# A change to a kernel

A Trainium2 kernel in Tile for eight cores. Each change is traced through the code before it is run; then its result is given, and at the end why.

## The inputs

From the reference program:

~~~python
D_MODEL = 1024
BATCH = 1
SEQ = 256
DEPTH = 2
N_MIXERS = 2
ATT_HEADS = 16
ATT_HEAD_DIM = D_MODEL // ATT_HEADS
MOBA_BLOCK = 256
MOBA_TOPK = 3
MOBA_Q_CHUNK = 64
RET_HEADS = 4
RET_KEY_DIM = D_MODEL // RET_HEADS
RET_VAL_DIM = 2 * RET_KEY_DIM
RET_CHUNK = 128
FFN_DIM = 2816
CONV_WIDTH = 3
LN_EPS = 1e-5
GN_EPS = 1e-5
DEEPNORM_ALPHA = (2.0 * DEPTH) ** 0.25
DEEPNORM_BETA = (8.0 * DEPTH) ** -0.25
N_ATT_LAYERS = (DEPTH + 1) // 2
N_RET_LAYERS = DEPTH // 2
NEG_INF = -1e30
kernel_name = "moba_retnet_interleaved_deepnorm_convffn"
_drawn_inputs = setup_float32
def setup_float32(seed: int = 0) -> dict:
    key = jax.random.key(0)
    ks = jax.random.split(key, 16)
    f32 = jnp.float32
    D, F = D_MODEL, FFN_DIM
    ret_in = 2 * RET_HEADS * RET_KEY_DIM + 2 * RET_HEADS * RET_VAL_DIM
    ret_v = RET_HEADS * RET_VAL_DIM
    def nrm(k, shape, fan_in, scale=1.0):
        return jax.random.normal(k, shape, f32) * (fan_in ** -0.5) * scale
    return {
        "x": jax.random.normal(ks[0], (BATCH, SEQ, D), f32),
        "att_w_in": nrm(ks[1], (N_ATT_LAYERS, D, 3 * D), D),
        "att_w_out": nrm(ks[2], (N_ATT_LAYERS, D, D), D, DEEPNORM_BETA),
        "ret_w_in": nrm(ks[3], (N_RET_LAYERS, D, ret_in), D),
        "ret_w_out": nrm(ks[4], (N_RET_LAYERS, ret_v, D), ret_v, DEEPNORM_BETA),
        "ret_gn_g": 1.0 + 0.02 * jax.random.normal(ks[5], (N_RET_LAYERS, ret_v), f32),
        "ret_gn_b": 0.02 * jax.random.normal(ks[6], (N_RET_LAYERS, ret_v), f32),
        "mix_ln_g": 1.0 + 0.02 * jax.random.normal(ks[7], (DEPTH, D), f32),
        "mix_ln_b": 0.02 * jax.random.normal(ks[8], (DEPTH, D), f32),
        "ffn_ln_g": 1.0 + 0.02 * jax.random.normal(ks[9], (DEPTH, D), f32),
        "ffn_ln_b": 0.02 * jax.random.normal(ks[10], (DEPTH, D), f32),
        "ffn_w_up": nrm(ks[11], (DEPTH, D, 2 * F), D),
        "ffn_conv_w": nrm(ks[12], (DEPTH, CONV_WIDTH, 2 * F), CONV_WIDTH),
        "ffn_conv_b": 0.02 * jax.random.normal(ks[13], (DEPTH, 2 * F), f32),
        "ffn_w_down": nrm(ks[14], (DEPTH, F, D), F, DEEPNORM_BETA),
    }
def setup_float32(seed=0):
    import zlib
    import numpy as np
    out = dict(_drawn_inputs(seed))
    spreads = {}
    factors = {'ret_gn_g': 8.0, 'ret_gn_b': 8.0, 'ffn_conv_b': 5.871}
    for name, (base, spread) in spreads.items():
        noise = np.random.default_rng([zlib.crc32(name.encode()), seed]).standard_normal(out[name].shape)
        drawn = base * np.exp(spread * noise) if base else spread * noise
        out[name] = __import__('jax').numpy.asarray(drawn.astype(out[name].dtype))
    for name, factor in factors.items():
        out[name] = (out[name] * factor).astype(out[name].dtype)
    return out
def setup_inputs():
    return {k: jnp.asarray(v).astype(jnp.bfloat16) for k, v in setup_float32(0).items()}
~~~

## The kernel

This version passes the check below. Parts that the changes do not touch are left out, as marked.

~~~python
import ml_dtypes
import numpy as np
from concourse import mybir
import concourse.bass as bass
from concourse.masks import make_identity
A = mybir.AluOpType
AF = mybir.ActivationFunctionType
AX = mybir.AxisListType
BF = mybir.dt.bfloat16
F32 = mybir.dt.float32
ALPHA = 4.0 ** 0.25
# ... lines 12 to 18 stand in the diff
    t = np.zeros((8, 128, 272), np.float32)
    for c in range(8):
        h = c // 2
        t[c, :, c] = 1.0
        t[c, :, 8 + 2 * h : 10 + 2 * h] = 1.0
# ... lines 24 to 38 left out
def kernel(tc, ins, outs):
    nc = tc.nc
    out = outs[0]
    V, S, G, T = nc.vector, nc.scalar, nc.gpsimd, nc.tensor
# ... lines 43 to 45 left out
    with (
        tc.sbuf_pool(name="cst", bufs=1) as P,
        tc.sbuf_pool(name="tmp", bufs=1) as W,
        tc.psum_pool(name="pmm", bufs=1) as PM,
        tc.psum_pool(name="psm", bufs=1) as PS,
    ):
        xn = P.tile([128, 2, 1024], BF, name="xn")
        xo = P.tile([128, 2, 128], BF, name="xo")
# ... lines 54 to 60 stand in the diff
        kb = P.tile([128, 2, 256], BF, name="kb")
        tri = P.tile([128, 128], BF, name="tri")
        one3 = P.tile([128, 1], BF, name="one3")
        oner = P.tile([128, 128], BF, name="oner")
        rows = P.tile([128, 128], BF, name="rows")
        gbrow = P.tile([128, 1024], BF, name="gbrow")
        idb = P.tile([128, 128], BF, name="idb")
        idf = P.tile([128, 128], F32, name="idf")
        exps = P.tile([128, 2], F32, name="exps")
        vT = P.tile([128, 128], BF, name="vT")
        vTf = P.tile([128, 128], F32, name="vTf")
# ... lines 72 to 75 left out
        def follow(ins_, dep):
            tc.add_manual_dep(
                ins_.ins, dep.ins.name,
# ... lines 79 to 81 left out
        def D(out, in_):
# ... lines 83 to 85 left out
            bulk.append(ins_)
            return ins_
        make_identity(nc, idb[:])
        G.memset(tri[:], 0.0)
        G.affine_select(out=tri[:], in_=tri[:], compare_op=A.is_ge, fill=-1e30, base=0, pattern=[[-1, 128]], channel_multiplier=1)
        x2 = ins["x"][0].rearrange("(h p) d -> h p d", p=128)
        wi = ins["att_w_in"][0].rearrange("(k p) (s c) -> s p k c", p=128, s=3)
# ... lines 93 to 110 left out
        for nm in ("mix_ln_g", "mix_ln_b", "ffn_ln_g", "ffn_ln_b"):
            D2(out=rows[r : r + 16, :], in_=ins[nm].rearrange("l (k c) -> (l k) c", c=128))
# ... lines 113 to 126 left out
        for nm in ("ret_gn_g", "ret_gn_b"):
            nc.sync.dma_start(out=rows[r : r + 2, :], in_=ins[nm][0, bass.ds(pid * 256, 256)].rearrange("(t c) -> t c", c=128))
# ... lines 129 to 140 left out
        D(out=xo[:], in_=ins["x"][0].rearrange("(h p) d -> p h d", p=128)[:, :, bass.ds(pid * 128, 128)])
        wo = ins["att_w_out"][0].rearrange("(k p) c -> p k c", p=128)
# ... lines 143 to 149 left out
            V.memset(cn[:, j, 1:2], -1.0 / n)
        def load_ffn(i):
            wu = ins["ffn_w_up"][i].rearrange("(k p) f -> p k f", p=128)
            ls = []
            for s in range(2):
# ... lines 155 to 163 stand in the diff
        late = load_ffn(0)
        for s, off in enumerate((hd * 256, hd * 256 + 1024, pid * 256 + 4096, pid * 256 + 2048)):
            for kh in range(2):
                late.append((w_ret[:, kh * 4 : kh * 4 + 4, s, :], wr[:, kh * 4 : kh * 4 + 4, bass.ds(off, 256)]))
        late.append((cst[:, 16:272], ct[:, 16:272]))
        wro = ins["ret_w_out"][0].rearrange("(k p) c -> p k c", p=128)
        for kh in range(4):
            late.append((w_ro[:, kh * 4 : kh * 4 + 4, :], wro[:, kh * 4 : kh * 4 + 4, bass.ds(pid * 128, 128)]))
        late += load_ffn(1)
        shared = []
        def rbuf(shape, dt, nm):
            t = P.tile(shape, dt, name=nm)
            shared.append(t)
            return t
# ... lines 178 to 187 stand in the diff
                sm = cc.sems[next(semi)]
                n = cc.remote_dma_broadcast_einops(dst, src, remote_sem=sm, repeat=pat)
                cc.wait_inc(sm, n, acquire=[dst])
            def a2a(dst, src):
# ... lines 192 to 194 left out
            own = P.tile([128, 8], F32, name="own")
            acol = P.tile([128, 3, 4], F32, name="acol")
            hcol = P.tile([128, 4], F32, name="hcol")
            xT = P.tile([128, 2, 8, 128], BF, name="xT")
            xr = P.tile([128, 2, 128], F32, name="xr")
            xrg = P.tile([128, 2, 128], F32, name="xrg")
# ... lines 201 to 204 left out
            rq = P.tile([128, 2, 256], BF, name="rq")
            rk = P.tile([128, 2, 256], BF, name="rk")
            rv = P.tile([128, 2, 256], BF, name="rv")
            pair = cst[:, 8:16].unsqueeze(2).to_broadcast([128, 8, 3])
# ... lines 209 to 215 stand in the diff
                def reg(fn):
                    assert name not in STEPS, name
                    STEPS[name] = fn
                    return fn
                return reg
            sv = {}
# ... lines 222 to 228 stand in the diff
                warm(f"S.w{j}", n, tag)
            def later(j):
                @step(f"S.l{j}")
                def _():
                    D(*late[j])
            for j in range(len(late)):
                later(j)
            @step("S.mz")
            def _():
                V.memset(qz[:], 0.0)
                V.memset(vz[:], 0.0)
            @step("S.mw")
            def _():
                V.memset(gbrow[:], 0.0)
            @step("S.dw")
            def _():
                for u, sfx in enumerate(("_g", "_b")):
                    nc.sync.dma_start(out=gbrow[u : u + 1, :], in_=ins["ffn_ln" + sfx][1:2, :])
            @step("S.mg")
            def _():
                V.memset(gbp[:], 0.0)
            @step("S.ms")
# ... lines 251 to 255 left out
            @step("S.ms0")
            def _():
                V.memset(sr_up[0][:], 0.0)
            @step("S.ms1")
            def _():
                V.memset(sr_up[1][:], 0.0)
            @step("S.ms2")
            def _():
                V.memset(sr_ret[:], 0.0)
            @step("S.ms3")
            def _():
                V.memset(rbt[:, 2:8, :], 0.0)
                V.memset(us[1][:, :, 0:2], 0.0)
            @step("S.ms4")
            def _():
                V.memset(w_up[1][:, :, :, 352:384], 0.0)
            @step("S.idf")
            def _():
                V.tensor_copy(idf[:], idb[:])
            @step("S.xo")
            def _():
                sv["xo"] = PS.tile([128, 2, 128], BF, name="pxo", tag="sB")
# ... lines 278 to 280 left out
            def _():
                V.tensor_scalar(xr[:], sv["xo"][:], ALPHA, None, op0=A.mult)
            @step("S.pv")
            def _():
                sv["pv"] = PS.tile([128, 128], BF, name="pv", tag="sB")
                T.transpose(sv["pv"][:], rows[:], idb[:])
            @step("S.pve")
            def _():
                V.tensor_copy(vT[:], sv["pv"][:])
                V.tensor_copy(vTf[:], sv["pv"][:])
# ... lines 291 to 305 left out
            def _():
                V.tensor_scalar(xrg[:], xr[:], col(OWN["mix_ln_g", 0]), None, op0=A.mult)
            chain = [("mix_ln", 0), ("ffn_ln", 0), ("mix_ln", 1), ("ffn_ln", 1)]
            def cols_of(j):
                @step(f"S.col{j}")
                def _():
                    nm, l = chain[j]
                    nm2, l2 = chain[j + 1]
# ... lines 314 to 319 left out
            def _():
                for j, nm in enumerate(("ret_gn_g", "ret_gn_b")):
                    V.tensor_scalar(hcol[:, 2 * j : 2 * j + 2], vTf[:, OWN[nm] : OWN[nm] + 2], 0.5, None, op0=A.mult)
# ... lines 323 to 340 left out
            def v_rows(kh):
                @step("S.rv" + "ab"[kh])
                def _():
                    if kh == 0:
                        sv["psr"] = PM.tile([128, 256], F32, name="psr", tag="mA1")
# ... lines 346 to 350 left out
            def _():
                S.activation(sr_ret[:, 6:8, :], sv["psr"][:], AF.Copy)
            def half(h):
                X = "AB"[h]
                TS = "s" + X
                hs = slice(h * 128, h * 128 + 128)
                B = {}
                def tmp(shape, dt, nm):
                    return W.tile(shape, dt, name=nm, tag=nm + X)
                def mmt(shape, dt, nm, slot):
                    return PM.tile(shape, dt, name=nm, tag=f"m{X}{slot}")
                ZN = 130 if h == 0 else 128
                def col_steps(pre, s, src, dst):
# ... lines 364 to 366 left out
                    def _():
                        B["cx", s] = tmp([128, 3, 2], BF, f"cx{s}")
                        V.tensor_copy(B["cx", s][:], src()[:, :, 128:130])
                    @step(f"{pre}ct{s}")
                    def _():
                        if s == 0:
                            B["sT"] = mmt([128, 2, 3, 128], BF, "sT", 2)
                        for j in range(3):
                            T.transpose(B["sT"][0:2, s, j, :], B["cx", s][:, j, :], idb[:])
                    @step(f"{pre}ce{s}")
                    def _():
                        S.activation(dst, B["sT"][0:2, s, :, :], AF.Copy)
                def smt(shape, dt, nm):
                    return PS.tile(shape, dt, name=nm, tag=TS)
                def stat_steps(pre, src, n, j, dst, masked):
                    @step(pre + "ps")
                    def _():
                        zt, sq = src()
                        B["pst"] = pst = smt([128, 3], F32, "pst")
                        for d in range(n):
                            T.matmul(pst[:, 0:1], sq[:, d, :], cn[:, j, 0:1], start=(d == 0), stop=(d == n - 1))
                        for d in range(n):
                            T.matmul(pst[:, 1:3], zt[:, d, :], cn[:, j, 0:2], start=(d == 0), stop=(d == n - 1))
                    @step(pre + "st")
                    def _():
                        if masked:
                            B["st"] = tmp([128, 8, 3], F32, "stm")
                            V.tensor_tensor(B["st"][:], B["pst"][:].unsqueeze(1).to_broadcast([128, 8, 3]), pair, op=A.mult)
                        else:
                            B["st"] = tmp([128, 3], F32, "st")
                            sv[pre + "st"] = V.tensor_copy(B["st"][:], B["pst"][:])
                    @step(pre + "sx")
                    def _():
                        (a2a if masked else gather)(dst[:], B["st"][:])
                def recv_steps(pre, recv, ri, rows_too=True):
                    @step(pre + "sr")
                    def _():
# ... lines 404 to 409 stand in the diff
                        @step(pre + "pw")
                        def _():
                            G.tensor_tensor(B["rr"][:, 4:5], B["ve"][:], exps[:, 0:1], op=A.pow)
                        @step(pre + "bm")
                        def _():
                            B["pb"] = smt([128, 2, 128], F32, "pb")
                            T.matmul(B["pb"][:, 0, :], B["rr"][:, 2:3].to_broadcast([128, 128]), idf[:], start=True, stop=True)
                        @step(pre + "bme")
                        def _():
                            B["nm"] = tmp([128, 128], F32, "nmu")[:]
                            S.activation(B["nm"], B["pb"][:, 0, :], AF.Copy)
                        @step(pre + "br")
                        def _():
                            T.matmul(B["pb"][:, 1, :], B["rr"][:, 4:5].to_broadcast([128, 128]), idf[:], start=True, stop=True)
                        @step(pre + "bre")
                        def _():
                            B["rs"] = tmp([128, 128], F32, "rstd")[:]
                            S.activation(B["rs"], B["pb"][:, 1, :], AF.Copy)
# ... lines 428 to 434 stand in the diff
                        G.tensor_tensor(B["r3"][:, 2:3], B["ve"][:], exps[:, 0:1], op=A.pow)
                    @step(pre + "sd")
                    def _():
                        V.tensor_tensor(B["r3"][:, 1:2], B["ve"][:], B["r3"][:, 2:3], op=A.mult)
                    @step(pre + "br")
                    def _():
                        B["pb"] = smt([128, 3, 128], F32, "pb")
                        T.matmul(B["pb"][0:3, 2, :], B["r3"][:], idb[:], start=True, stop=True)
                    @step(pre + "rw")
                    def _():
                        B["rb"] = rbt[:, ri, :]
                        S.activation(rbt[0:3, ri, :], B["pb"][0:3, 2, :], AF.Copy)
                    @step(pre + "bc")
                    def _():
                        for u, r in ((0, 2), (1, 0)):
                            T.matmul(B["pb"][:, u, :], idb[:, r : r + 1].to_broadcast([128, 128]), rbt[:, ri, :], start=True, stop=True)
                    @step(pre + "bre")
                    def _():
                        B["bc"] = W.tile([128, 2, 128], F32, name="bc", tag="bc" + X)
                        S.activation(B["bc"][:], B["pb"][:, 0:2, :], AF.Copy)
                        B["rs"] = B["bc"][:, 0, :]
                        B["nm"] = B["bc"][:, 1, :]
                def res_steps(pre, j):
                    @step(pre + "ra")
                    def _():
                        B["ra"] = tmp([128, 128], F32, "ra")
                        RA.tensor_tensor(B["ra"][:], B["z"][:, 0, :], B["nm"], op=A.add)
                    @step(pre + "rb")
                    def _():
                        RA.tensor_tensor(B["ra"][:], B["ra"][:], B["rs"], op=A.mult)
                    @step(pre + "ro")
                    def _():
                        B["ro"] = tmp([128, 2, 128], F32, "ro")
                        for u in (1, 0):
                            S.activation(B["ro"][:, u, :], B["ra"][:], AF.Identity, bias=acol[:, j, 2 * u + 1 : 2 * u + 2], scale=acol[:, j, 2 * u : 2 * u + 1])
                def z_steps(pre, i, res, gcol):
                    @step(pre + "zg")
                    def _():
                        B["zg"] = tmp([128, 128], BF, "zg")
                        sv[pre + "zg"] = V.scalar_tensor_tensor(B["zg"][:], B["py"][:], gcol, res()[1], op0=A.mult, op1=A.add)
                    @step(pre + "zx")
                    def _():
                        gather(R_z[i][h][:, :, 0:128], B["zg"][:])
                    @step(pre + "z")
                    def _():
                        B["z"] = tmp([128, 1, 128], F32, "z")
                        V.tensor_tensor(B["z"][:, 0, :], B["py"][:], res()[0], op=A.add)
# ... lines 482 to 509 left out
                def _():
                    for i in range(2):
                        V.tensor_scalar(qz[i * 64 : i * 64 + 64, i, hs], B["pq"][i * 64 : i * 64 + 64, :], 0.125, None, op0=A.mult)
# ... lines 513 to 518 left out
                def _():
                    S.activation(kT[:, hs], B["pk"][:], AF.Copy)
# ... lines 521 to 526 left out
                def _():
                    for i in range(2):
                        S.activation(vz[:, h, i, i * 64 : i * 64 + 64], B["pv"][:, i * 64 : i * 64 + 64], AF.Copy)
# ... lines 530 to 538 left out
                def _():
                    for i in range(2):
                        T.matmul(B["ps"][:, i, 0:nk], qz[:, i, hs], kT[:, 0:nk], start=False, stop=(i == 1), skip_group_check=True)
                @step(p0 + "mx")
                def _():
                    B["nmx"] = tmp([128, 2], F32, "nmx")
                    V.tensor_reduce(B["nmx"][:], B["ps"][:, :, 0:nk], axis=AX.X, op=A.max, negate=True)
# ... lines 546 to 553 left out
                    def _():
                        S.activation(dum[:], B["su"][:, 0:1], AF.Gelu)
# ... lines 556 to 561 left out
                        V.tensor_scalar(B["pn"][:, i, 0:nk], B["pe"][:, i, 0:nk], rs[:, i : i + 1], None, op0=A.mult)
# ... lines 563 to 569 left out
                def _():
                    B["pT"] = tmp([128, 2, 2, 128], BF, "pT")
                    V.tensor_copy(B["pT"][:, :, 0 : h + 1, :], B["ptp"][:, :, 0 : h + 1, :])
# ... lines 573 to 581 left out
                def _():
                    B["ao"] = tmp([128, 128], BF, "ao")
                    sv[X + ".a.oe"] = S.activation(B["ao"][:], B["po"][:], AF.Copy)
                @step(p0 + "ox")
                def _():
                    gather(R_o[h][:], B["ao"][:])
                @step(p0 + "y")
                def _():
                    B["py"] = smt([128, 128], F32, "py")
                    for k in range(8):
                        T.matmul(B["py"][:], w_o[:, k, :], R_o[h][:, k, :], start=(k == 0), stop=(k == 7))
                z_steps(p0, 0, lambda: (xr[:, h, :], xrg[:, h, :]), col(OWN["mix_ln_g", 0]))
                def ffn(l, zi, zo, gcol):
                    p0 = f"{X}.f{l}."
                    sr, u, zr = sr_up[l], us[l], R_z[zi][h]
                    def up(s, j):
                        def go():
                            if j == 0:
                                B["pu", s] = mmt([128, 3, ZN], F32, "pu", s)
                            for k in range(8):
                                T.matmul(B["pu", s][:, j, :], w_up[l][:, k, s, j * 128 : j * 128 + 128], zr[:, k, :],
# ... lines 603 to 605 left out
                    for s in range(2):
                        for j in range(3):
                            up(s, j)
                        col_steps(p0, s, lambda s=s: B["pu", s], sr[0:2, s, :])
                    def corr(s):
                        @step(f"{p0}k{s}")
                        def _():
                            for j in range(3):
                                T.matmul(B["pu", s][:, j, 0:128], sr[:, s, j * 128 : j * 128 + 128], B["rb"],
                                         start=False, stop=(j == 2), skip_group_check=True)
                        @step(f"{p0}ue{s}")
                        def _():
                            V.tensor_tensor(u[:, s * 3 : s * 3 + 3, 2 + h * 128 : 130 + h * 128], B["pu", s][:, :, 0:128],
                                            B["rs"].unsqueeze(1).to_broadcast([128, 3, 128]), op=A.mult)
                        @step(f"{p0}c{s}")
                        def _():
                            B["pc", s] = p = mmt([128, 3, 128], F32, "pc", 2 - 2 * s)
                            for t in range(3):
                                for w in range(3):
                                    T.matmul(p[:, t, :], dgi(l, s, t, w),
# ... lines 626 to 672 stand in the diff
                    p0 = f"{X}.r."
                    zr = R_z[1][h]
                    recv_steps(p0, R_s[1][h], 2 + h)
                    def proj(b, j):
                        def go():
                            if j == 0:
                                B["rp", b] = mmt([128, 3, ZN], F32, "prp", b)
                            m = b * 3 + j
                            for k in range(8):
                                T.matmul(B["rp", b][:, j, :], w_ret[:, k, m // 2, (m % 2) * 128 : (m % 2) * 128 + 128], zr[:, k, :],
                                         start=(j == 0 and k == 0), stop=False, skip_group_check=True)
                        step(f"{p0}p{b}{j}")(go)
                    for b in range(2):
                        for j in range(3):
                            proj(b, j)
                        col_steps(p0, b, lambda b=b: B["rp", b], sr_ret[0:2, b * 3 : b * 3 + 3, :])
                    def pcorr(b):
                        @step(f"{p0}k{b}")
                        def _():
                            for j in range(3):
                                T.matmul(B["rp", b][:, j, 0:128], sr_ret[:, b * 3 + j, :], B["rb"],
# ... lines 694 to 697 left out
                    def _():
                        B["rpv"] = mmt([128, 256], F32, "prv", 2)
                        for k in range(8):
                            T.matmul(B["rpv"][:], zr[:, k, 0:128], w_ret[:, k, 3, :], start=(k == 0), stop=False)
                    @step(p0 + "rc")
                    def _():
                        B["rc"] = tmp([128, 1], F32, "rc")
                        V.tensor_copy(B["rc"][:], B["r3"][:, 2:3])
                    @step(p0 + "kv")
                    def _():
                        T.matmul(B["rpv"][:], B["rb"], sr_ret[:, 6:8, :], start=False, stop=True)
                    def rstd2():
                        return B["rs"].unsqueeze(1).to_broadcast([128, 2, 128])
                    @step(p0 + "qe")
                    def _():
                        V.tensor_tensor(rq[:, :, hs], B["rp", 0][:, 0:2, 0:128], rstd2(), op=A.mult)
                    @step(p0 + "ke")
                    def _():
                        V.tensor_tensor(rk[:, 0, hs], B["rp", 0][:, 2, 0:128], B["rs"], op=A.mult)
                        V.tensor_tensor(rk[:, 1, hs], B["rp", 1][:, 0, 0:128], B["rs"], op=A.mult)
                    @step(p0 + "ve")
                    def _():
                        S.activation(rv[:, h, :], B["rpv"][:], AF.Copy, scale=B["rc"][:])
                    @step(p0 + "gge")
                    def _():
                        B["gg"] = tmp([128, 2, 128], F32, "gg")
                        V.tensor_tensor(B["gg"][:], B["rp", 1][:, 1:3, 0:128], rstd2(), op=A.mult)
# ... lines 725 to 745 left out
                    def _():
                        B["rof"] = tmp([128, 2, 128], BF, "rof")
                        S.activation(B["rof"][:], B["rpo"][:], AF.Copy)
                    @step(p0 + "oq")
                    def _():
                        B["rsq"] = tmp([128, 2, 128], BF, "rsq")
                        S.activation(B["rsq"][:], B["rpo"][:], AF.Square)
# ... lines 753 to 755 left out
                    def _():
                        B["th"] = tmp([128, 2, 128], F32, "th")
                        S.activation(B["th"][:], B["gg"][:], AF.Tanh, scale=0.5)
                    @step(p0 + "sg")
                    def _():
                        V.scalar_tensor_tensor(B["gg"][:], B["th"][:], 1.0, B["gg"][:], op0=A.add, op1=A.mult)
# ... lines 762 to 770 left out
                        V.tensor_tensor(B["om"][:], B["rof"][:], B["nm"].unsqueeze(1).to_broadcast([128, 2, 128]), op=A.add)
                        for t in range(2):
                            V.scalar_tensor_tensor(B["om"][:, t, :], B["gg"][:, t, :], hcol[:, t : t + 1], B["om"][:, t, :], op0=A.mult, op1=A.mult)
# ... lines 774 to 776 left out
                            V.tensor_tensor(B["om"][:, t, :], B["om"][:, t, :], B["rs"], op=A.mult)
# ... lines 778 to 780 left out
                        def _():
                            gather(R_r[h][t][:], B["og", t][:])
# ... lines 783 to 790 left out
                    z_steps(p0, 2, lambda: (B["ro"][:, 0, :], B["ro"][:, 1, :]), col(OWN["mix_ln_g", 1]))
# ... lines 792 to 794 left out
                def tr(b):
                    @step(f"{p0}t{b}")
                    def _():
                        B["pf", b] = mmt([128, 512], F32, "pf", 1 + b)
                        for k in range(4):
                            T.matmul(B["pf", b][:, k * 128 : k * 128 + 128], R_z[3][h][:, b * 4 + k, :], idb[:], start=(k == 0), stop=False, skip_group_check=True)
                tr(0)
                tr(1)
                @step(p0 + "sr")
                def _():
                    B["rr"] = rr = W.tile([128, 5], F32, name="rr", tag=f"rr{X}", bufs=2)
                    V.tensor_reduce(rr[:, 0:3], R_s[3][h][:].rearrange("p r c -> p c r"), axis=AX.X, op=A.add)
                    B["ve"] = ve = tmp([128, 1], F32, "ve")
                    V.scalar_tensor_tensor(ve[:], rr[:, 1:2], rr[:, 2:3], rr[:, 0:1], op0=A.mult, op1=A.add)
                    V.tensor_scalar(ve[:], ve[:], EPS, EPS, op0=A.add, op1=A.max)
                @step(p0 + "pw")
                def _():
                    G.tensor_tensor(B["rr"][:, 4:5], B["ve"][:], exps[:, 0:1], op=A.pow)
                @step(p0 + "sd")
                def _():
                    V.tensor_tensor(B["rr"][:, 3:4], B["ve"][:], B["rr"][:, 4:5], op=A.mult)
                @step(p0 + "br")
                def _():
                    B["pb"] = smt([128, 128], F32, "pbe")
                    T.transpose(B["pb"][0:2, :], B["rr"][:, 2:4], idf[:])
                @step(p0 + "rw")
                def _():
                    V.tensor_copy(rbt[0:2, 6 + h, :], B["pb"][0:2, :])
                def fin(b):
                    @step(f"{p0}k{b}")
                    def _():
                        T.matmul(B["pf", b][:], rbt[:, 6 + h, :], gbrow[:, b * 512 : b * 512 + 512], start=False, stop=True, skip_group_check=True)
                    @step(f"{p0}f{b}")
                    def _():
                        B["of", b] = of = tmp([128, 512], BF, f"of{b}")
                        if b == 0:
                            S.activation(of[:], B["pf", b][:], AF.Copy, scale=B["rr"][:, 4:5])
                        else:
                            V.tensor_scalar(of[:], B["pf", b][:], B["rr"][:, 4:5], None, op0=A.mult)
                    @step(f"{p0}s{b}")
                    def _():
                        nc.sync.dma_start(out=out[0, h * 128 : h * 128 + 128, b * 512 : b * 512 + 512], in_=B["of", b][:])
                fin(0)
                fin(1)
# ... lines 839 to 891 stand in the diff
            with tc.manual_schedule(engines={ET.PE, ET.DVE, ET.Activation, ET.Pool, ET.SP}):
                for nm in ORDER:
                    STEPS[nm]()
~~~

## The check

Each version is built for the chip and then run in the instruction-level simulator with its race detector on. The run must end, and the outputs must be finite and agree with the reference within bounds. A version can fail by a data race, a semaphore race, a deadlock, NaN or inf, wrong values, a read of memory that it has not written, or a refusal by the build. The simulator fills memory that was never written with NaN and refuses most reads of bytes that still belong to an earlier tile. Tile gives a tile its slot at its first write; tiles of one tag take their slots in the order in which the code first writes them, while other ready work may be reordered; a deadlock over slots is found when the kernel is built.

## Change 1, to the kernel above

~~~diff
--- before.py
+++ after.py
@@ -12,7 +12,7 @@
 EIGHT = ("core_a", "core_b", "hbm")
 EPS = 1e-5
 def input_shard_spec():
-    return {"ffn_w_down": (None, EIGHT, None)}
+    return {"ffn_w_down": (None, None, EIGHT)}
 def _const_table():
     q = np.arange(128)[None, :].astype(np.float64)
     k = np.arange(128)[:, None].astype(np.float64)
@@ -54,7 +54,7 @@
         w_in = P.tile([128, 8, 3, 128], BF, name="w_in")
         w_o = P.tile([128, 8, 128], BF, name="w_o")
         w_up = [P.tile([128, 8, 2, 384], BF, name=f"w_up{i}") for i in range(2)]
-        w_dn = [P.tile([128, 3, 1024], BF, name=f"w_dn{i}") for i in range(2)]
+        w_dn = [P.tile([128, 3, 8, 128], BF, name=f"w_dn{i}") for i in range(2)]
         w_ret = P.tile([128, 8, 4, 256], BF, name="w_ret")
         w_ro = P.tile([128, 16, 128], BF, name="w_ro")
         cst = P.tile([128, 272], F32, name="cst")
@@ -155,9 +155,11 @@
                 for kh in range(4):
                     ls.append((w_up[i][:, kh * 2 : kh * 2 + 2, s, 0:352],
                                wu[:, kh * 2 : kh * 2 + 2, bass.ds(pid * 352 + s * 2816, 352)]))
+            wd = ins["ffn_w_down"][i].rearrange("(r f) c -> f r c", r=8)
             for t in range(3):
                 n = 128 if t < 2 else 96
-                ls.append((w_dn[i][0:n, t, :], ins["ffn_w_down"][i, t * 128 : t * 128 + n, :]))
+                for rh in range(2):
+                    ls.append((w_dn[i][0:n, t, rh * 4 : rh * 4 + 4, :], wd[t * 128 : t * 128 + n, rh * 4 : rh * 4 + 4, :]))
             return ls
         hd = nc.sync.snap(pid // 2)
         wr = ins["ret_w_in"][0].rearrange("(k p) f -> p k f", p=128)
@@ -178,10 +180,10 @@
         R_o = [rbuf([128, 8, 128], BF, f"R_o{h}") for h in range(2)]
         R_z = [[rbuf([128, 8, 130 if h == 0 and i < 3 else 128], BF, f"R_z{i}_{h}") for h in range(2)] for i in range(4)]
         R_s = [[rbuf([128, 8, 3], F32, f"R_s{i}_{h}") for h in range(2)] for i in range(4)]
-        R_f = [[rbuf([128, 8, 128], BF, f"R_f{i}_{h}") for h in range(2)] for i in range(2)]
+        R_f = [[[rbuf([128, 8, 128], BF, f"R_f{i}_{h}_{t}") for t in range(3)] for h in range(2)] for i in range(2)]
         R_g = [rbuf([128, 8, 3], F32, f"R_g{h}") for h in range(2)]
         R_r = [[rbuf([128, 8, 128], BF, f"R_r{h}_{t}") for t in range(2)] for h in range(2)]
-        NS = 2 * (1 + 4 + 4 + 2 + 1 + 2)
+        NS = 2 * (1 + 4 + 4 + 6 + 1 + 2)
         with tc.collective(replica_groups=[list(range(8))], shared_outs=[t[:] for t in shared], sems=NS) as cc:
             semi = iter(range(NS))
             def gather(dst, src, pat="R p f -> S p R f"):
@@ -209,7 +211,7 @@
             dum = P.tile([128, 1], F32, name="dum")
             def col(r):
                 return own[:, r : r + 1]
-            WARM = [(22, "sA"), (8, "sB")] + [(4, "mA2")] * 12
+            WARM = [(22, "sA"), (8, "sB")] + [(4, "mA2")] * 10
             RA = V
             STEPS = {}
             def step(name):
@@ -222,7 +224,9 @@
             def warm(nm, n, tag):
                 @step(nm)
                 def _():
-                    pw = (PS if tag[0] == "s" else PM).tile([128, 128], F32, name="pwarm", tag=tag)
+                    if tag != "mA2" or "warm" not in sv:
+                        sv["warm"] = (PS if tag[0] == "s" else PM).tile([128, 128], F32, name="pwarm", tag=tag)
+                    pw = sv["warm"] if tag == "mA2" else sv.pop("warm")
                     for _ in range(n):
                         T.matmul(pw[:], oner[:], oner[:], start=True, stop=True)
             for j, (n, tag) in enumerate(WARM):
@@ -404,6 +408,8 @@
                         B["rr"] = rr = W.tile([128, 5], F32, name="rr", tag=f"rr{X}", bufs=2)
                         V.tensor_reduce(rr[:, 0:3], recv[:].rearrange("p r c -> p c r"), axis=AX.X, op=A.add)
                         B["ve"] = ve = tmp([128, 1], F32, "ve")
+                        if rows_too:
+                            B["r3"] = tmp([128, 3], BF, "r3")
                         V.scalar_tensor_tensor(ve[:], rr[:, 1:2], rr[:, 2:3], rr[:, 0:1], op0=A.mult, op1=A.add)
                         V.tensor_scalar(ve[:], ve[:], EPS, EPS, op0=A.add, op1=A.max)
                     if not rows_too:
@@ -428,7 +434,6 @@
                         return
                     @step(pre + "rm")
                     def _():
-                        B["r3"] = tmp([128, 3], BF, "r3")
                         V.tensor_copy(B["r3"][:, 0:1], B["rr"][:, 2:3])
                     @step(pre + "pw")
                     def _():
@@ -626,47 +631,30 @@
                                              u[:, s * 3 + t, w + h * 128 : w + h * 128 + 128], start=(w == 0), stop=(w == 2))
                     corr(0)
                     corr(1)
-                    @step(p0 + "ge")
-                    def _():
-                        B["ga"] = tmp([128, 3, 128], BF, "ga")
-                        for t in range(3):
+                    def hidden(t):
+                        n = 128 if t < 2 else 96
+                        @step(f"{p0}ge{t}")
+                        def _():
+                            B["ga", t] = tmp([128, 128], BF, f"ga{t}")
                             c = CB[l, 0][t]
-                            S.activation(B["ga"][:, t, :], B["pc", 0][:, t, :], AF.Gelu, bias=vTf[:, c : c + 1])
-                    @step(p0 + "hd")
-                    def _():
-                        B["hid"] = tmp([128, 3, 128], BF, "hid")
-                        for t in range(3):
+                            S.activation(B["ga", t][:], B["pc", 0][:, t, :], AF.Gelu, bias=vTf[:, c : c + 1])
+                        @step(f"{p0}hd{t}")
+                        def _():
+                            B["hid", t] = tmp([128, 128], BF, f"hid{t}")
                             c = CB[l, 1][t]
-                            V.scalar_tensor_tensor(B["hid"][:, t, :], B["pc", 1][:, t, :], vTf[:, c : c + 1], B["ga"][:, t, :], op0=A.add, op1=A.mult)
-                    def down(b, c0, nc_):
-                        @step(f"{p0}d{b}")
-                        def _():
-                            if b == 0:
-                                B["pa"] = tmp([128, 8, 128], BF, "pa")
-                            B["pd", b] = p = mmt([128, nc_, 128], F32, "pd", (b + 1) % 3)
-                            for c in range(nc_):
-                                for t in range(3):
-                                    n = 128 if t < 2 else 96
-                                    cs = (c0 + c) * 128
-                                    T.matmul(p[:, c, :], w_dn[l][0:n, t, cs : cs + 128], B["hid"][0:n, t, :], start=(t == 0), stop=(t == 2))
-                        @step(f"{p0}de{b}")
-                        def _():
-                            if b == 1:
-                                V.tensor_copy(B["pa"][:, c0 : c0 + nc_, :], B["pd", b][:])
-                            else:
-                                S.activation(B["pa"][:, c0 : c0 + nc_, :], B["pd", b][:], AF.Copy)
-                    down(0, 0, 4)
-                    down(1, 4, 2)
-                    down(2, 6, 2)
-                    @step(p0 + "dx")
-                    def _():
-                        a2a(R_f[l][h][:], B["pa"][:])
+                            V.scalar_tensor_tensor(B["hid", t][:], B["pc", 1][:, t, :], vTf[:, c : c + 1], B["ga", t][:], op0=A.add, op1=A.mult)
+                        @step(f"{p0}dx{t}")
+                        def _():
+                            gather(R_f[l][h][t][0:n], B["hid", t][0:n])
+                        @step(f"{p0}y{t}")
+                        def _():
+                            if t == 0:
+                                B["py"] = smt([128, 128], F32, "py")
+                            for r in range(8):
+                                T.matmul(B["py"][:], w_dn[l][0:n, t, r, :], R_f[l][h][t][0:n, r, :], start=(t == 0 and r == 0), stop=(t == 2 and r == 7))
+                    for t in range(3):
+                        hidden(t)
                     res_steps(p0, 0 if l == 0 else 2)
-                    @step(p0 + "y")
-                    def _():
-                        B["py"] = smt([128, 128], F32, "py")
-                        for k in range(8):
-                            T.matmul(B["py"][:], idb[:], R_f[l][h][:, k, :], start=(k == 0), stop=(k == 7))
                     z_steps(p0, zo, lambda: (B["ro"][:, 0, :], B["ro"][:, 1, :]), gcol)
                 ffn(0, 0, 1, col(OWN["ffn_ln_g", 0]))
                 def retention():
@@ -839,53 +827,54 @@
             half(0)
             half(1)
             ORDER = (
-                "S.w0 S.ms3 S.mz S.ms0 S.ms2 S.ms1 A.a.x1 S.mw A.a.x0 S.idf "
-                "A.a.xe1 S.ms4 A.a.xe0 S.mg S.ms A.a.q A.a.qe A.a.k A.a.ke S.l0 "
-                "A.a.sb A.a.sc B.a.x0 A.a.mx B.a.x1 B.a.xe0 A.a.ex S.w1 B.a.xe1 S.l1 "
-                "A.a.pn A.a.v S.l2 B.a.q A.a.ve A.a.pt B.a.k B.a.qe A.a.pte B.a.sb "
-                "S.l3 B.a.ke A.a.o S.pv B.a.v S.l4 A.a.oe S.pve A.a.ox B.a.sc "
-                "S.l5 S.gb B.a.ve S.xo S.w2 S.dg011 S.w3 S.xoe B.a.mx S.w4 "
-                "S.dg010 S.w5 S.l6 S.own B.a.ex S.l7 S.xrg S.col0 A.a.y S.l8 "
-                "S.dg001 S.dg012 A.a.zg A.a.z A.a.zx B.a.pn A.a.zq S.l9 S.gt A.a.ps "
-                "S.hcol S.l10 B.a.pt A.a.st S.col2 A.a.sx S.l11 B.a.pte S.col1 B.a.o "
-                "S.dg000 S.w6 B.a.oe S.w7 S.dg002 B.a.ox A.f0.u00 S.l12 A.f0.u10 A.f0.u01 "
-                "A.f0.sr S.l13 A.f0.u02 A.f0.rm S.l14 A.f0.pw A.f0.u11 A.f0.cx0 A.f0.ct0 A.f0.sd "
-                "B.a.y S.l15 A.f0.ce0 A.f0.br A.f0.u12 B.a.z A.f0.rw B.a.zg B.a.zq A.f0.bc "
-                "A.f0.k0 A.f0.cx1 B.a.zx A.f0.bre B.a.ps S.l16 A.f0.ct1 B.a.st A.f0.ue0 A.f0.ce1 "
-                "B.a.sx S.l17 A.f0.ra A.f0.k1 A.f0.c0 A.f0.rb A.f0.ue1 S.l18 A.f0.ro A.f0.c1 "
-                "A.f0.ge B.f0.u00 S.l19 B.f0.u01 A.f0.hd B.f0.u10 B.f0.sr S.l20 A.f0.d0 B.f0.rm "
-                "B.f0.pw S.l21 A.f0.d1 A.f0.de0 B.f0.sd A.f0.d2 A.f0.de1 S.l22 B.f0.br B.f0.u02 "
-                "A.f0.de2 B.f0.rw A.f0.dx S.l23 B.f0.k0 B.f0.bc B.f0.u11 B.f0.bre B.f0.u12 B.f0.ue0 "
-                "S.l24 B.f0.k1 B.f0.ra B.f0.c0 B.f0.ue1 S.l25 S.rva B.f0.rb B.f0.ge S.dg101 "
-                "S.l26 A.f0.y S.dg102 B.f0.ro B.f0.c1 A.f0.zg A.f0.z S.rvb A.f0.zx B.f0.hd "
-                "S.l27 A.f0.zq S.w8 S.rve A.f0.ps S.l28 S.w9 A.f0.st B.f0.d0 S.dg112 "
-                "S.l29 A.f0.sx S.dg110 B.f0.d1 B.f0.de0 S.dg100 B.f0.d2 B.f0.de1 S.l30 A.r.p00 "
-                "B.f0.de2 S.dg111 A.r.p01 B.f0.dx A.r.p10 S.l31 A.r.p11 A.r.sr S.l32 A.r.v "
-                "A.r.rm S.l33 A.r.pw A.r.sd A.r.rc A.r.p12 S.l34 A.r.br B.f0.y A.r.cx1 "
-                "A.r.rw A.r.kv A.r.p02 B.f0.z A.r.ve B.f0.zg S.dw A.r.bc B.f0.zq S.w10 "
-                "B.f0.zx A.r.cx0 A.r.bre B.f0.ps A.r.ct0 A.r.ra A.r.ct1 A.r.ce0 A.r.rb B.f0.st "
-                "A.r.ce1 A.r.k0 B.f0.sx A.r.ro A.r.k1 A.r.qe S.w11 A.r.gge B.r.p10 A.r.ke "
-                "A.r.th B.r.p11 B.r.sr A.r.sc B.r.rm B.r.p00 A.r.sg B.r.pw A.r.rp B.r.p01 "
-                "A.r.sb B.r.sd B.r.rc B.r.br B.r.p02 B.r.rw B.r.bc B.r.p12 B.r.bre A.r.o "
-                "B.r.ra B.r.k0 B.r.k1 A.r.oq B.r.rb B.r.v A.r.oe B.r.ke B.r.ro B.r.gge "
-                "B.r.qe B.r.kv B.r.th A.r.gps B.r.ve B.r.sc A.r.gst S.w12 B.r.sg A.r.gsx "
-                "S.w13 B.r.rp B.r.sb B.r.o A.r.gsr B.r.oe B.r.oq A.r.gbm A.r.gpw B.r.gps "
-                "A.r.gbme B.r.gst A.r.gbr A.r.om B.r.gsx A.r.gbre B.r.gsr A.r.og0 B.r.gbm B.r.gpw "
-                "A.r.og1 B.r.gbme A.r.rx0 B.r.gbr B.r.om A.r.rx1 B.r.gbre B.r.og0 A.r.y0 B.r.og1 "
-                "B.r.rx0 A.r.y1 B.r.rx1 A.r.zg A.r.z A.r.zx B.r.y0 A.r.zq A.r.ps B.r.y1 "
-                "A.r.st A.r.sx B.r.z A.f1.u00 B.r.zg B.r.zq A.f1.u01 A.f1.sr B.r.zx A.f1.u02 "
-                "A.f1.rm A.f1.pw B.r.ps A.f1.u10 B.r.st A.f1.sd A.f1.cx0 B.r.sx A.f1.u11 A.f1.ct0 "
-                "B.f1.u00 B.f1.sr A.f1.ce0 A.f1.u12 B.f1.rm B.f1.pw A.f1.br B.f1.u01 A.f1.cx1 A.f1.rw "
-                "B.f1.sd B.f1.br A.f1.ct1 B.f1.u02 A.f1.ce1 A.f1.bc B.f1.rw A.f1.k1 B.f1.bc A.f1.bre "
-                "B.f1.k0 B.f1.u10 B.f1.bre A.f1.ra B.f1.ra A.f1.k0 B.f1.rb B.f1.u11 A.f1.ue0 B.f1.ro "
-                "B.f1.u12 A.f1.ue1 A.f1.c0 A.f1.rb B.f1.ue0 B.f1.k1 A.f1.c1 A.f1.ge B.f1.ue1 B.f1.c0 "
-                "A.f1.ro A.f1.hd B.f1.c1 B.f1.ge A.f1.d0 B.f1.hd A.f1.d1 A.f1.de0 A.f1.d2 A.f1.de1 "
-                "B.f1.d0 A.f1.de2 A.f1.dx B.f1.d1 B.f1.de0 B.f1.d2 B.f1.de1 B.f1.de2 B.f1.dx A.f1.y "
-                "A.f1.zg A.f1.z A.f1.zx A.f1.zq B.f1.y A.f1.ps B.f1.z A.f1.st B.f1.zg B.f1.zq "
-                "A.e.t0 A.f1.sx B.f1.zx B.f1.ps A.e.t1 B.f1.st A.e.sr B.f1.sx A.e.pw B.e.t1 "
-                "B.e.sr B.e.t0 A.e.sd A.e.br B.e.pw A.e.rw A.e.k0 B.e.sd B.e.br A.e.k1 "
-                "A.e.f0 B.e.rw A.e.f1 B.e.k0 A.e.s0 B.e.k1 B.e.f0 A.e.s1 B.e.f1 B.e.s0 "
-                "B.e.s1 "
+                "S.w0 S.mw S.mz S.ms3 S.idf S.ms4 S.mg A.a.x0 S.ms A.a.x1 "
+                "A.a.xe0 S.ms1 A.a.xe1 S.ms2 S.ms0 A.a.q A.a.qe A.a.k S.l0 A.a.sb "
+                "A.a.ke A.a.sc B.a.x0 A.a.mx B.a.x1 B.a.xe0 A.a.ex A.a.v S.w1 S.l1 "
+                "A.a.ve A.a.pn B.a.xe1 S.l2 S.pv S.w2 S.pve A.a.pt B.a.q S.own "
+                "S.dg012 B.a.k A.a.pte B.a.qe S.l3 A.a.o B.a.sb B.a.ke S.gb A.a.oe "
+                "S.xo S.l4 S.dg011 B.a.v A.a.ox S.col0 S.l5 B.a.sc S.xoe B.a.ve "
+                "S.w3 S.dg010 B.a.mx S.w4 S.w5 S.w6 S.xrg B.a.ex S.w7 S.l6 "
+                "S.col1 S.w8 S.hcol S.dg000 S.w9 S.l7 S.w10 S.gt B.a.pn A.a.y "
+                "S.l8 S.w11 A.a.z B.a.pt A.a.zg A.a.zq B.a.pte A.a.zx S.l9 S.col2 "
+                "B.a.o S.l10 S.dg001 A.a.ps B.a.oe A.a.st S.l11 S.dg002 B.a.ox A.a.sx "
+                "A.f0.u00 S.l12 A.f0.u01 S.l13 A.f0.u02 S.l14 A.f0.u10 A.f0.cx0 A.f0.sr S.l15 "
+                "A.f0.u11 A.f0.rm A.f0.u12 A.f0.pw A.f0.ct0 B.a.y S.l16 A.f0.cx1 A.f0.sd A.f0.ce0 "
+                "A.f0.br A.f0.ct1 S.l17 B.a.z A.f0.rw B.a.zg A.f0.ce1 A.f0.bc A.f0.k0 A.f0.bre "
+                "B.a.zx A.f0.k1 S.l18 B.a.zq A.f0.ra A.f0.ue0 B.a.ps A.f0.ue1 A.f0.c0 S.l19 "
+                "B.a.st A.f0.rb A.f0.c1 B.a.sx A.f0.ge1 S.l20 A.f0.ge0 A.f0.ro A.f0.hd1 A.f0.hd0 "
+                "B.f0.u00 S.l21 A.f0.dx1 A.f0.dx0 A.f0.ge2 B.f0.u01 A.f0.hd2 B.f0.u02 A.f0.dx2 S.l22 "
+                "B.f0.u10 B.f0.sr B.f0.u11 B.f0.rm S.l23 B.f0.pw B.f0.u12 B.f0.sd S.l24 B.f0.br "
+                "S.rva B.f0.rw B.f0.k0 B.f0.k1 B.f0.bc S.l25 S.rvb B.f0.bre B.f0.ra A.f0.y0 "
+                "S.rve B.f0.ue0 A.f0.y1 B.f0.rb B.f0.ue1 A.f0.y2 B.f0.ro B.f0.c0 A.f0.z S.l26 "
+                "A.f0.zg A.f0.zq B.f0.c1 S.dg102 A.f0.zx B.f0.ge2 S.l27 B.f0.ge0 A.f0.ps S.dg112 "
+                "B.f0.ge1 S.l28 B.f0.hd0 B.f0.hd2 B.f0.dx0 B.f0.hd1 B.f0.dx2 A.f0.st S.dg101 B.f0.dx1 "
+                "A.f0.sx S.l29 S.dg111 A.r.p00 S.l30 S.dg100 A.r.p01 S.dg110 A.r.p02 S.l31 "
+                "A.r.p10 S.l32 A.r.cx0 B.f0.y0 A.r.sr B.f0.y1 A.r.rm A.r.pw B.f0.y2 S.l33 "
+                "A.r.rc A.r.sd A.r.br A.r.p11 S.l34 B.f0.zg A.r.rw B.f0.z A.r.p12 B.f0.zx "
+                "S.l35 B.f0.zq A.r.ct0 A.r.cx1 B.f0.ps A.r.ce0 A.r.ct1 B.f0.st A.r.bc A.r.ce1 "
+                "B.f0.sx A.r.k0 S.l36 A.r.bre A.r.k1 A.r.v A.r.ra S.dw A.r.qe A.r.ke "
+                "B.r.p00 S.l37 A.r.gge A.r.kv S.l38 A.r.rb A.r.sc A.r.th B.r.p10 B.r.sr "
+                "A.r.ve B.r.p11 A.r.ro A.r.sg S.l39 B.r.pw B.r.rm A.r.rp B.r.p12 A.r.sb "
+                "B.r.rc S.l40 B.r.sd A.r.o B.r.br B.r.p01 A.r.oe A.r.oq B.r.p02 B.r.rw "
+                "A.r.gps B.r.k1 B.r.bc A.r.gst B.r.v A.r.gsx B.r.bre B.r.gge B.r.kv A.r.gsr "
+                "B.r.th B.r.k0 B.r.ve B.r.qe A.r.gbm A.r.gpw B.r.ke A.r.gbme A.r.om A.r.gbr "
+                "B.r.sc A.r.gbre B.r.rp A.r.og0 B.r.o A.r.og1 B.r.oq A.r.rx0 B.r.oe B.r.sg "
+                "B.r.gps A.r.rx1 B.r.ra B.r.sb B.r.rb B.r.gst B.r.ro B.r.gsx A.r.y0 A.r.y1 "
+                "B.r.gsr B.r.gpw B.r.gbm A.r.zg A.r.z B.r.gbr B.r.gbme A.r.zx A.r.zq B.r.om "
+                "A.r.ps B.r.gbre A.r.st B.r.og1 A.r.sx A.f1.u10 B.r.og0 B.r.rx1 A.f1.u11 A.f1.sr "
+                "B.r.rx0 A.f1.u12 A.f1.rm A.f1.u00 A.f1.pw A.f1.cx1 A.f1.u01 A.f1.sd A.f1.u02 B.r.y0 "
+                "A.f1.cx0 B.r.y1 A.f1.br A.f1.ct0 B.r.zg A.f1.rw A.f1.ct1 B.r.z A.f1.ce0 A.f1.bc "
+                "B.r.zx B.r.zq A.f1.k0 A.f1.bre B.r.ps A.f1.ce1 A.f1.ra B.r.st A.f1.k1 A.f1.rb "
+                "B.r.sx A.f1.ue0 B.f1.u10 A.f1.ro A.f1.ue1 B.f1.u11 B.f1.sr B.f1.u12 B.f1.rm A.f1.c0 "
+                "B.f1.pw A.f1.c1 B.f1.sd A.f1.ge2 A.f1.ge1 B.f1.br B.f1.u00 A.f1.ge0 A.f1.hd2 B.f1.rw "
+                "A.f1.hd0 B.f1.bc A.f1.dx2 B.f1.u01 A.f1.hd1 B.f1.bre A.f1.dx0 A.f1.dx1 B.f1.u02 B.f1.ra "
+                "B.f1.rb B.f1.k0 B.f1.k1 B.f1.ro B.f1.ue0 B.f1.ue1 B.f1.c0 B.f1.c1 B.f1.ge1 B.f1.ge0 "
+                "A.f1.y0 B.f1.ge2 B.f1.hd1 B.f1.hd0 A.f1.y1 B.f1.dx1 B.f1.hd2 B.f1.dx0 A.f1.y2 B.f1.dx2 "
+                "A.f1.z A.f1.zg A.f1.zq A.f1.zx A.f1.ps A.f1.st B.f1.y0 A.f1.sx B.f1.y1 B.f1.y2 "
+                "A.e.sr A.e.t1 A.e.t0 B.f1.z A.e.pw B.f1.zg B.f1.zq B.f1.zx B.f1.ps A.e.sd "
+                "A.e.br B.f1.st B.f1.sx A.e.rw A.e.k0 A.e.k1 A.e.f0 B.e.t0 B.e.sr B.e.t1 "
+                "A.e.s0 A.e.f1 B.e.pw A.e.s1 B.e.sd B.e.br B.e.rw B.e.k0 B.e.k1 B.e.f0 "
+                "B.e.f1 B.e.s0 B.e.s1 "
             ).split()
             assert sorted(ORDER) == sorted(STEPS), set(ORDER) ^ set(STEPS)
             ET = mybir.EngineType
~~~

### Trace

1. The diff, in order.
- `input_shard_spec`: `ffn_w_down` is cut on D rather than F, so each core holds [2, 2816, 128].
- `w_dn`: [128,3,1024] becomes [128,3,8,128], the same 6144 bytes.
- `load_ffn`: three w_dn loads become six.
- `R_f`: four buffers become twelve; `NS` goes from 28 to 36.
- `WARM`: twelve mA2 entries become ten, and all mA2 warms share one tile.
- `r3`: its tile() call moves from `rm` to `sr`.
- FFN tail: `ge/hd/d/de/dx/y` become `ge{t}/hd{t}/dx{t}/y{t}`. Tags `pa`, `ga`, `hid` and the mX0..2 `pd` tiles go; `ga{t}`, `hid{t}` arrive, and `py` spans three steps.
- `ORDER` is rewritten.

2. Is the weight slice right? With r=8, `"(r f) c -> f r c"` gives f=352, so `wd` is [352,8,128]. At t=0, rh=0 the source is rows 0..127, r 0..3: [128,4,128], matching `w_dn[i][0:128, 0, 0:4, :]`. At t=2, rh=1 it is rows 256..351, r 4..7: [96,4,128] on both sides. The last row is 7*352+351=2815, in bounds. The up columns start at `pid * 352`, so rank r's hidden rows are features r*352+t*128+p, exactly the `wd` indexing.

3. Is the product the same? `y{t}` takes lhsT `w_dn[l][0:n, t, r, :]` = [n, 128 output columns] and rhs `R_f[l][h][t][0:n, r, :]` = [n, 128 tokens], giving [column, token]. The removed identity product had the same layout. The 24 matmuls start at t=0,r=0 and stop at t=2,r=7, and cover 8*352=2816 terms. Both operands are bf16 in SBUF from partition 0, output fp32 in PSUM, 512 bytes. The column shard is the core's 128 columns, as in `xo` with `pid * 128`.

4. Are rows 96..127 of the third slice read before being written? `gather(R_f[l][h][t][0:n], B["hid", t][0:n])` moves 96 rows, and `y2` reads 96 rows of R_f and of w_dn. `ge2` and `hd2` compute all 128 rows locally, as the old code did; the extra rows never leave the core.

5. Semaphores: per half there are 1 output gather, 4 z gathers, 4 statistics, 6 FFN, 1 group norm and 2 retention gathers, which is 18; twice that is 36 = NS. Each call takes `next(semi)` and waits for its own returned `n`. A.f0 calls dx1, dx0, dx2 in one Python order for all cores, so indices agree. `acquire=[dst]` names the same 96- or 128-row slice that `y{t}` reads. Each R_f buffer receives one gather, so no second remote write lands on a reader.

6. Do the late loads still match? 14+8+1+4+14 = 41, indices 0..40, and ORDER runs to `S.l40`. w_dn[0] is l8..l13, before A.f0.y0. w_ret is l14..l21, before S.rva. The mask is l22, w_ro l23..l26, w_up[1] l27..l34, w_dn[1] l35..l40, all before A.f1.u10 and A.f1.y0. No consumer is issued ahead of its load.

7. Space: R_f grows by eight buffers of 2048 bytes, 16 KiB; the two `pa` tiles drop 4 KiB; `ga` and `hid` keep 768 bytes per half. Net +12 KiB. The large visible tiles (w_up 24, w_dn 12, w_ret 16, R_f 24, R_z about 16, the rest smaller) leave clear room under the roughly 208 KiB that the Trainium skill gives, though left-out tiles prevent an exact total.

8. Can `py` deadlock its one-slot tag? A.f0.y0, y1, y2 hold sA until A.f0.z and zg; the A steps between are only those. The next sA tile is the `pst` of A.f0.ps, after both readers. B.f0.y0..y2 hold sB; A.r.br between them uses sA. B.f0.zg and z precede B.f0.ps. The f1 runs are A.f1.y0..y2, z, zg, ps and B.f1.y0..y2, z, zg, ps. Nothing cuts in.

9. Can the shared warm tile deadlock mA2? w0 and w1 pop their tiles. w2 creates the mA2 tile, and w3..w11 rewrite it, so it lives from S.w2 to S.w11. The visible mA2 users start at A.f0.ct0, after w11. Inside the interval lie A.a.pt and A.a.o, whose tile lines are left out; A.a.ve, the reader of pv, precedes w2. If `ptp` or `po` sat on mA2, w3 would need a released tile. No printed line puts them there, so this stays a residual risk.

10. Other PSUM tiles: pu0 on mA0 is read by ue0 before c1 writes mA0. sT on mA2 is read by ce1 before c0. pc0 and pc1 are read through ge2 and hd2 before A.r.p00 and A.r.ct0. psr on mA1 starts after A.f0.ue1, and S.rve reads it before A.r.p10. A.r.v takes mA2 after A.r.ce1.

11. Python names under the new ORDER: B.r.pw comes before B.r.rm, and A.f0.rm before A.f0.pw; `r3` now exists from `sr`, so pw may write column 2 first, and sd and br follow both. ct0, which makes sT, precedes ct1 in f0, r and f1, even though A.f1.cx1 precedes cx0. `rb` is set by rw before every k step. B.r.ra uses `nm` before B.r.gbme rebinds it. B.f0.z uses `ro` before B.r.ro. B.r.sg precedes B.r.sb, and both precede og.

12. B.r.gbr now precedes B.r.gbme in one bank. Does its start destroy `pb[:, 0, :]`? The Trainium skill's PSUM page says that first_mm clears bits, not data, over the bank. The two products use disjoint columns and neither accumulates later, so gbme copies the mean intact; its dependency on the bank is tracked by Tile. `gpw` precedes gbr, so the rstd column is written.

13. Weighing: layout, counts, semaphores, loads and visible slots agree. The riskiest new access is `R_f[l][h][t][0:n, r, :]` in `y{t}`, closed by `cc.wait_inc(sm, n, acquire=[dst])` on the same slice. The remaining doubt is the shared warm tile against left-out attention slots. The forecast is a pass.

Verdict before the run: it passes the check (chance of passing: 77 in 100).

### Result

The version passed the check.

## Why change 1 passed

A near version read memory that it had not written, or went out of bounds:

~~~text
concourse.bass_interp.WorkerFailure: Worker process crashed during simulation: 1 (exit code 1), 2 (exit code 1), 5 (exit code 1), 8 (exit code 1)
Worker 1 raised RuntimeError: Attempt to read data for sbuf tensor r3_1118 (id: 160) accessed memory that's potentially conflicting with
- r3_775 (line 363, id: 127)
(The other workers' errors are in this exception's `raised`, and on stderr.)
~~~

From that version to this one:

~~~diff
--- before.py
+++ after.py
@@ -409,4 +409,6 @@
                         V.tensor_reduce(rr[:, 0:3], recv[:].rearrange("p r c -> p c r"), axis=AX.X, op=A.add)
                         B["ve"] = ve = tmp([128, 1], F32, "ve")
+                        if rows_too:
+                            B["r3"] = tmp([128, 3], BF, "r3")
                         V.scalar_tensor_tensor(ve[:], rr[:, 1:2], rr[:, 2:3], rr[:, 0:1], op0=A.mult, op1=A.add)
                         V.tensor_scalar(ve[:], ve[:], EPS, EPS, op0=A.add, op1=A.max)
@@ -433,5 +435,4 @@
                     @step(pre + "rm")
                     def _():
-                        B["r3"] = tmp([128, 3], BF, "r3")
                         V.tensor_copy(B["r3"][:, 0:1], B["rr"][:, 2:3])
                     @step(pre + "pw")
~~~

The place that could most easily break is the small `r3` tile, because the new `ORDER` runs one `pw` step before its `rm`: `B.r.pw B.r.rm` stands in it, and every other `rm` precedes its `pw`. `pw` writes `B["r3"][:, 2:3]` by name. In the near version the name was bound only inside `rm`, so at `B.r.pw` the dictionary still held the half's previous `r3`, the one bound at `B.f0.rm`. The Pool power then went into the old tile, and `rm` afterwards bound a new tile of the same tag and wrote column 0 alone. Column 2 of the new tile was never written under its own name, yet `sd`, `br` and `rc` read it. The message fits: a read of `r3_1118` met bytes still belonging to `r3_775`. It does not print the steps, but the diff between the two versions leaves `ORDER` alone, and `B.r` is the only place in it where `pw` precedes `rm`.

This version binds `B["r3"] = tmp([128, 3], BF, "r3")` in `sr` under `if rows_too:`. In the printed `ORDER` each `sr` precedes its own `pw` and `rm`, so both writes name the new tile in either order, and `sd` and `br` come after both. The deciding rule, from the task's check and the message, is that most reads of bytes still belonging to an earlier tile are refused, as the read of `r3` was.

The trace in hindsight. The forecast was right. Step 11 decided it: "`r3` now exists from `sr`, so pw may write column 2 first". Step 13 instead named `R_f` as the riskiest access; the near version's failure was at `r3`. Step 8 misplaces `A.r.br`: it stands after `B.f0.y2` and before `B.f0.zg`, not between the `y` steps; it uses sA, so the conclusion stands. Step 9 puts its risk on the wrong step: `w3` rewrites the tile that `w2` made, so it is `ptp` or `po` that would have had to wait for the slot. Step 7 could not form a full total and step 9 rested on left-out tile lines for `A.a.pt` and `A.a.o`; the pass settles both for this build and simulator, nothing about the chip.

To carry over. When a reordered step list lets a step that writes a tile by a dictionary name run before the step that binds it, check that the binding stands in a step preceding every writer of that tile.
